# Two-branch recurrence and windowed-attention block with gated merge and embedding residual

A Trainium2 kernel in raw Bass, and a series of changes to it. Each change is traced through the code, then its result is given.

Weights stream through a ring of three slots: SP loads a unit, scalar copies a high part into `w_hi`, vector subtracts it to give `w_lo`, and tensor runs three matmuls per tile and raises `unit_done`. Eight heads of 18 units produce `z_a` and `z_b`, which go to `z_dram`; a merge phase gates them into `y_dram`; four `out_group` trips add the residual into `x2g` and write the transposed `x2t` to `x2t_dram`; four `ple_group` trips form the output. Pool brings pairs of tiles back from DRAM into the two slots of `back`, where scalar and vector split them into `z_hi` and `z_lo`, and later into `act_hi` and `act_lo`. PSUM is held as `mm_ps` with three banks and `ax_ps` with five. Counting semaphores, raised by `then_inc` and awaited by `wait_ge`, are all that orders the queues.

## The inputs

The reference program's inputs, by name, type and shape:

~~~text
x: float32 [1, 512, 2048]
p: float32 [1, 1, 512, 256]
norm_g: float32 [1, 2048]
w_in: float32 [1, 2048, 13312]
hgrn_lb: float32 [1, 2, 1024]
hgrn_onorm: float32 [1, 128]
na_qnorm: float32 [1, 128]
na_knorm: float32 [1, 128]
na_rpb: float32 [1, 8, 15, 31]
w_branch_a: float32 [1, 1024, 2048]
w_branch_b: float32 [1, 1024, 2048]
w_out: float32 [1, 2048, 2048]
ple_norm: float32 [1, 2048]
w_ple_gate: float32 [1, 2048, 2048]
w_ple: float32 [1, 256, 2048]
~~~

## The kernel

This version passes the check below. Parts that the changes do not touch are left out, as marked.

~~~python
from contextlib import ExitStack
import concourse.bass as bass
from concourse import mybir
ALU = mybir.AluOpType
ACT = mybir.ActivationFunctionType
F32 = mybir.dt.float32
F32R = mybir.dt.float32r
U32 = mybir.dt.uint32
AX = mybir.AxisListType
P = 128
RING = 3
AHEAD = 2
GRID_W, KH, KW = 64, 8, 16
CHUNK = 128
LEVELS = (64, 32, 16, 8)
BASE = 8
NL = len(LEVELS) + 2
EPS, F_MIN, NEG = 1e-6, 1e-6, -1e30
HQ, HF, HB, HI, HG, NQ, NK, NV, NG = range(9)
def build_kernel(nc, x, p, norm_g, w_in, hgrn_lb, hgrn_onorm, na_qnorm, na_knorm, na_rpb,
                 w_branch_a, w_branch_b, w_out, ple_norm, w_ple_gate, w_ple, out):
    S, D = x.shape[1], x.shape[2]
    HW = w_branch_a.shape[1]
    H = HW // P
    PLE = p.shape[3]
    NT, KT, PT = S // P, D // P, PLE // P
    NR, NC = 2 * KH - 1, 2 * KW - 1
    ROWS = S // GRID_W
    assert S == 512 and D == 2048 and H == 8 and ROWS == KH and PT == 2
    SCALE = float(P) ** -0.5
    COL = [0, 2 * HW, 3 * HW, HW, 4 * HW, 5 * HW, 6 * HW, 7 * HW, 8 * HW]
    MA, MB = 9 * HW, 9 * HW + D
    NU = 18
    U_MERGE = H * NU
    U_OUT = U_MERGE + 6 * KT
    U_PLE = U_OUT + 6 * 4
    U_END = U_PLE + 6 * 4
    OUT_KT = [3, 3, 3, 3, 2, 2]
    DREAD = {HQ: 1, HG: 2, NQ: 3, NK: 4, NG: 5}
# ... lines 40 to 49 left out
    z_dram = nc.dram_tensor("z_dram", [2 * H, P, S], F32, kind="Internal").ap()
    y_dram = nc.dram_tensor("y_dram", [KT, P, S], F32, kind="Internal").ap()
    x2_dram = nc.dram_tensor("x2_dram", [4, P, NT * 512], F32, kind="Internal").ap()
    x2t_dram = nc.dram_tensor("x2t_dram", [KT, P, S], F32, kind="Internal").ap()
    rpb_dram = nc.dram_tensor("rpb_dram", [H, GRID_W * NR * P], F32, kind="Internal").ap()
    with ExitStack() as ctx:
        ctx.enter_context(nc.allow_non_contiguous_dma(reason="norm weights, one element per partition"))
        def sb(name, shape, dt=F32, where=ctx):
            return where.enter_context(nc.sbuf_tensor(name, shape, dt))
        def sem(name):
            return ctx.enter_context(nc.semaphore(name))
# ... lines 61 to 78 left out
        mm_ps = ctx.enter_context(nc.psum_tensor("mm_ps", [P, 3, 512], F32))
        ax_ps = ctx.enter_context(nc.psum_tensor("ax_ps", [P, 5, 512], F32))
# ... lines 81 to 168 left out
        POOL_STEPS = 12 + 2 * (2 * len(LEVELS) + 2)
        block = ctx.enter_context(nc.Block())
        class Units:
            def __init__(self, first, step=0, r=0):
                self.first, self.step, self.r = first, step, r
# ... lines 174 to 187 left out
        def split_hi(act, us, i, width=1024):
            s = us.slot(i)
            act.wait_ge(raw_ready[s], us.fills(i) * 16)
            if us.reuses(i):
                act.wait_ge(unit_done, us.num(i) - (RING - 1))
            nc.scalar.activation(w_hi[:, s, 0:width], w_raw[:, s, 0:width], ACT.Copy).then_inc(hi_done, 1)
        def split_lo(dve, us, i, width=1024):
            s = us.slot(i)
            dve.wait_ge(hi_done, us.num(i) + 1)
            if us.reuses(i):
                dve.wait_ge(unit_done, us.num(i) - (RING - 1))
            nc.vector.tensor_tensor(w_lo[:, s, 0:width], w_raw[:, s, 0:width],
                                    w_hi[:, s, 0:width].bitcast(F32), ALU.subtract).then_inc(lo_done, 1)
        def out_width(i):
            return OUT_KT[i % 6] * 512
# ... lines 203 to 214 left out
        ST = [dict(q=slice(CHUNK, S), k=slice(0, S - CHUNK)), dict(q=slice(0, S - CHUNK), k=slice(CHUNK, S))]
        FEED = [[0, 1, 2], [3, 2, 1]]
# ... lines 217 to 219 left out
        def acc(t):
            return mm_ps[:, t, :] if t < 3 else ax_ps[:, 0, :]
# ... lines 222 to 229 left out
        def _(sp):
# ... lines 231 to 235 left out
            def head(h):
                us = Units(0, NU, h)
                for i in range(NU):
                    if isinstance(h, int) and i < 2:
                        continue
                    load_w(sp, us, i, win_v[:, 8 * (i % 2):8 * (i % 2) + 8, bass.ds(h * P + COL[i // 2], P)])
                    if i == 7 and not isinstance(h, int):
                        sp.wait_ge(normed, 3 * h)
                        sp.dma_start(z_dram[bass.ds(h - 1, 1)].rearrange("a p s -> p (a s)"), z_a[:, :]).then_inc(za_stored, 16)
                    if i == 10:
                        if isinstance(h, int):
                            sp.wait_ge(rpb_out, 16 * H)
                            sp.wait_ge(h_lo, KT)
                        else:
                            sp.wait_ge(s_biased, 4 * h)
                        for r2 in range(2):
                            src = rpb_rows(h, r2)
                            dst = bias[r2 * GRID_W:(r2 + 1) * GRID_W, :].rearrange("c (d j) -> c d j", j=GRID_W)
                            sp.dma_start(dst, src).then_inc(bias_in, 16)
                    if i == 13 and not isinstance(h, int):
                        sp.wait_ge(zb_ready, h)
                        sp.dma_start(z_dram[bass.ds(h + (H - 1), 1)].rearrange("a p s -> p (a s)"), z_b[:, :]).then_inc(zb_stored, 16)
# ... lines 258 to 286 left out
            def out_group(c, is_first=False):
                us = Units(U_OUT, 6, c)
                for i, kn in enumerate(OUT_KT):
                    k = sum(OUT_KT[:i])
                    load_w(sp, us, i, wo_v[:, k:k + kn, bass.ds(c * 512, 512)])
                    if is_first and i == 1:
                        store_y(KT - 2)
                    if is_first and i == 3:
                        store_y(KT - 1)
                if not is_first:
                    sp.wait_ge(x2_ready, 4 * c)
                    sp.dma_start(x2_dram[bass.ds(c - 1, 1)].rearrange("a p s -> p (a s)"),
                                 x2g[:, :, :].rearrange("p t j -> p (t j)")).then_inc(x2_stored, 16)
                    sp.wait_ge(x2t_ready, 4 * c)
                    sp.dma_start(x2t_dram[bass.ds(4 * c - 4, 4)].rearrange("f p s -> p f s"),
                                 x2t[:, :, :]).then_inc(x2t_stored, 16)
                sp.dma_start(xg[:, :, :], x_v[:, :, bass.ds(c * 512, 512)]).then_inc(xg_in, 16)
                sp.dma_start(pn_c[:, :], pn_v[bass.ds(c, 1)].rearrange("c p f -> p (c f)")).then_inc(pn_in, 16)
# ... lines 305 to 316 left out
            def store_out(c):
                for t in range(NT):
                    sp.wait_ge(res_ready, 4 * c + (t + 1))
                    sp.dma_start(out_v[:, t, bass.ds(c * 512, 512)], res[:, t, :]).then_inc(out_stored, 16)
            def ple_group(c, is_first=False):
                us = Units(U_PLE, 6, c)
                for i in range(6):
                    ple_unit(us, i, c)
                if is_first:
                    sp.wait_ge(x2_ready, 16)
                    sp.wait_ge(x2_stored, 16 * 3)
                    sp.wait_ge(x2_last, 16)
                else:
                    store_out(c - 1)
                sp.dma_start(xg[:, :, :].rearrange("p t j -> p (t j)"),
                             x2_dram[bass.ds(c, 1)].rearrange("a p s -> p (a s)")).then_inc(x2_in, 16)
# ... lines 333 to 338 left out
        def _(pool):
# ... lines 340 to 401 left out
            def head(h):
                for d in range(2):
                    key_scale(h, d)
                    key_sides(h, d)
                pool.wait_ge(bias_in, 32 * h + 32)
                v = bias[:, :].rearrange("p (d j) -> p d j", j=GRID_W)
                w = m_win[:, :].rearrange("p (a j) -> p a j", a=1).to_broadcast([P, NR - 1, GRID_W])
                nc.gpsimd.tensor_tensor(v, v, w, ALU.add).then_inc(bias_ready, 1)
# ... lines 410 to 416 left out
            pool.wait_ge(za_stored, 16 * (H - 1))
            pool.wait_ge(zb_stored, 16 * (H - 1))
            pool.wait_ge(za_last, 16)
            pool.wait_ge(zb_last, 16)
            for q in range(H):
                if q >= 2:
                    pool.wait_ge(z_lo_done, 2 * (q - 1))
                pool.dma_start(back[:, q % 2], z_dram[2 * q:2 * q + 2].rearrange("f p s -> p f s")).then_inc(z_in[q % 2], 16)
            def bring(n, src):
                if n >= 2:
                    pool.wait_ge(a_lo_done, 2 * (n - 1))
                q = n % (KT // 2)
                pool.dma_start(back[:, n % 2], src[2 * q:2 * q + 2].rearrange("f p s -> p f s")).then_inc(a_in[n % 2], 16)
            pool.wait_ge(unit_done, U_OUT - 4)
            for n in range(KT // 2):
                pool.wait_ge(y_stored, 16 * (KT - 3 if n < KT // 2 - 2 else KT - 2 if n < KT // 2 - 1 else KT))
                bring(n, y_dram)
            pool.wait_ge(y_ready, KT)
            pool.dma_start(p_in[:, :, :], p_v).then_inc(p_landed, 16)
            for n in range(KT // 2, KT):
                if n == KT // 2:
                    pool.wait_ge(unit_done, U_PLE)
                    pool.wait_ge(x2t_stored, 16 * 3)
                if n == KT // 2 + 1:
                    pool.wait_ge(x2_ready, 16)
                    pool.dma_start(x2_dram[3], x2g[:, :, :].rearrange("p t j -> p (t j)")).then_inc(x2_last, 16)
                    pool.wait_ge(x2t_ready, 16)
                    pool.dma_start(x2t_dram[12:16].rearrange("f p s -> p f s"), x2t[:, :, :]).then_inc(x2t_last, 16)
                if n == KT - 2:
                    pool.wait_ge(x2t_last, 16)
                bring(n, x2t_dram)
            pool.wait_ge(x2_last, 16)
        @block.scalar
        def _(act):
            A = nc.scalar.activation
            act.wait_ge(eps_ready, 1)
            for t in range(NT):
                act.wait_ge(x_ready[t], 16)
                if t:
                    act.wait_ge(x_sumsq, t)
                A(x_sq[:, :], x_in[:, t, :], ACT.Square, accum_out=stat[:, 0, t:t + 1]).then_inc(x_sumsq, 1)
                act.wait_ge(x_sumsq, t + 1)
                A(stat[:, 1, t:t + 1], stat[:, 0, t:t + 1], ACT.Sqrt, bias=eps_c[:, :], scale=1.0 / D).then_inc(x_root, 1)
            split_hi(act, Units(0), 0)
            split_hi(act, Units(0), 1)
            act.wait_ge(const_in, 64)
            for k in range(KT):
                act.wait_ge(h_turned, k + 1)
                A(act_hi[:, k, :], ax_ps[:, k % 5, :], ACT.Copy, scale=norm_c[:, k:k + 1]).then_inc(h_hi, 1)
            act.wait_ge(lb_step, 1)
            A(lb_col[:, 2, :], lb_col[:, 1, :], ACT.Exp).then_inc(lb_step, 1)
            def chain(h, d):
                act.wait_ge(forget, 4 * h + (2 * d + 2))
                A(logf[:, d, :], logf[:, d, :], ACT.Ln).then_inc(log_ready, 1)
                if not (isinstance(h, int) and d == 0):
                    act.wait_ge(intra_done, 2 * h + d)
                for l in range(NL):
                    act.wait_ge(dif_ready, 12 * h + (6 * d + l + 1))
                    e = dif[:, l % 2, :]
                    if l < len(LEVELS):
                        for side, sign in (("q", 1.0), ("k", -1.0)):
                            last = A(halves(lev[:, l, :], LEVELS[l], d, side), halves(e, LEVELS[l], d, side),
                                     ACT.Exp, scale=sign)
                    elif l == len(LEVELS):
                        A(base_q[:, :], e, ACT.Exp)
                        last = A(base_k[:, :], e, ACT.Exp, scale=-1.0)
                    else:
                        if not isinstance(h, int):
                            act.wait_ge(o_done, h)
                        v = cum[:, d, :].rearrange("p (c u) -> p c u", u=CHUNK)
                        r = (CHUNK - 1) * (1 - d)
                        A(tot[:, d, :], v[:, :, r], ACT.Exp)
                        A(st_q[:, d, ST[d]["q"]], cum[:, d, ST[d]["q"]], ACT.Exp)
                        last = A(st_k[:, ST[d]["k"]], dif[:, l % 2, ST[d]["k"]], ACT.Exp, scale=-1.0)
                    last.then_inc(dec_ready, 1)
            def keys_t(h, d):
                act.wait_ge(intra_done, 2 * h + (d + 1))
                if not (isinstance(h, int) and d == 0):
                    act.wait_ge(upd_done, 2 * h + d)
                A(st_kt[:, :], ax_ps[:, 3, 0:3 * P], ACT.Copy).then_inc(kt_ready, 1)
            def root(h, m):
                act.wait_ge(ms_done, 3 * h + (m + 1))
# ... lines 499 to 501 left out
            def tile(h, j):
                ps = mm_ps[:, j % 3, :]
                act.wait_ge(unit_done, NU * h + (2 * j + 2))
                if j in (HF, HB):
                    A(logf[:, j - HF, :], ps, ACT.Sigmoid)
# ... lines 507 to 520 left out
            def late(i, g):
                if i == 0:
                    root(g, 2)
                    tile(g, NG)
                    act.wait_ge(vt_done, 2 * g + 2)
                    A(n_v[:, :], ax_ps[:, 3, :], ACT.Copy).then_inc(val_ready, 1)
                if 1 <= i <= 4:
                    t = i - 1
# ... lines 529 to 531 left out
                if 3 <= i <= 6:
                    t = i - 3
                    act.wait_ge(pt_done, 4 * g + (t + 1))
                    if t >= 2:
                        act.wait_ge(pv_done, 4 * g + (t - 1))
                    A(prob_t[:, t % 2, :], ax_ps[:, 2 + t % 2, :], ACT.Copy).then_inc(pt_ready, 1)
            def head(h):
                us = Units(0, NU, h)
                for i in range(NU):
                    split_hi(act, us, i + AHEAD)
                    if not isinstance(h, int):
                        late(i, h - 1)
                    if i == 9:
                        keys_t(h, 0)
                    if i == 12:
                        keys_t(h, 1)
                    if i == 10:
                        act.wait_ge(vt_done, 2 * h + 1)
                        A(val[:, :], ax_ps[:, 3, :], ACT.Copy).then_inc(val_ready, 1)
                    if i in (14, 16):
                        root(h, (i - 14) // 2)
                    if i == 16:
                        act.wait_ge(o_done, h + 1)
                        act.wait_ge(ms_done, 3 * h + 2)
                        A(sqr[:, :], ax_ps[:, 4, :], ACT.Square).then_inc(osq_ready, 1)
                    if i % 2 == 0 and i >= 2:
                        tile(h, i // 2 - 1)
                    if i == 5:
                        chain(h, 0)
                    if i == 9:
                        chain(h, 1)
            head(0)
            with act.Fori(1, H) as h:
                head(h)
            def merge_gate(n, b, slot, done):
                act.wait_ge(unit_done, done)
                if not (isinstance(n, int) and n < 2):
                    act.wait_ge(y_ready, n - 1)
                A(g_ab[:, slot, b, :], mm_ps[:, b, :], ACT.Sigmoid).then_inc(gate_ready, 1)
            us = Units(U_MERGE)
            for i in range(8):
                split_hi(act, us, i + AHEAD)
                late(i, H - 1)
                if i in (2, 4):
                    merge_gate(0, i // 2 - 1, 0, us.num(i))
                if i == 6:
                    merge_gate(1, 0, 1, us.num(i))
            def merge_pair(r, is_first=False):
                us = Units(U_MERGE + 8, 12, r)
                for i in range(12):
                    split_hi(act, us, i + AHEAD)
                    if is_first and i == 0:
                        for k in range(2 * H):
                            act.wait_ge(z_in[k // 2 % 2], 16 * (k // 4 + 1))
                            A(z_hi[:, k, :], back[:, k // 2 % 2, k % 2, :], ACT.Copy).then_inc(z_hi_done, 1)
                    if i in (0, 4, 6, 10):
                        n, b, s = {0: (1, 1, 1), 4: (2, 0, 0), 6: (2, 1, 0), 10: (3, 0, 1)}[i]
                        merge_gate(r * 2 + n, b, s, us.num(i))
            merge_pair(0, is_first=True)
            with act.Fori(1, KT // 2 - 1) as r:
                merge_pair(r)
            def act_hi_tiles(k0, k1, phase):
                for k in range(k0, k1):
                    n = phase * (KT // 2) + k // 2
                    act.wait_ge(a_in[n % 2], 16 * (n // 2 + 1))
                    A(act_hi[:, k, :], back[:, n % 2, k % 2, :], ACT.Copy).then_inc(a_hi_done, 1)
            us = Units(U_OUT - 4)
            for i in range(4):
                split_hi(act, us, i + AHEAD, 1024 if i < 2 else out_width(i - 2))
                if i == 0:
                    merge_gate(KT - 1, 1, 1, us.num(0))
                    act.wait_ge(unit_done, U_OUT - 4)
                act_hi_tiles(4 * i, min(4 * i + 4, 14), 0)
            act_hi_tiles(14, KT, 0)
            def squares(c):
                for t in range(NT):
                    act.wait_ge(x2_ready, 4 * c + (t + 1))
                    if not (isinstance(c, int) and c == 0 and t == 0):
                        act.wait_ge(x2_sq, 4 * c + t)
                    if t == 0 and not (isinstance(c, int) and c == 0):
                        act.wait_ge(ss_sum, c + 1)
                    A(junk[:, :], x2g[:, t, :], ACT.Square, accum_out=ssq[:, t:t + 1]).then_inc(x2_sq, 1)
            def turn_out(c):
                act.wait_ge(pn_in, 16 * c + 16)
                for f in range(4):
                    act.wait_ge(x2_turned, 4 * c + (f + 1))
                    A(x2t[:, f, :], ax_ps[:, 1 + f, :], ACT.Copy, scale=pn_c[:, f:f + 1]).then_inc(x2t_ready, 1)
            def out_group(c, is_first=False):
                us = Units(U_OUT, 6, c)
                for i in range(6):
                    if i == 4 and isinstance(c, int) and c == 3:
                        act.wait_ge(pw_raw, 16)
                    split_hi(act, us, i + AHEAD, out_width(i + AHEAD))
                    if is_first and i == 1:
                        for k in range(PT):
                            act.wait_ge(p_turned, k + 1)
                            A(p_hi[:, k, :], ax_ps[:, 1 + k, :], ACT.Copy).then_inc(p_hi_done, 1)
                    if not is_first and i == 1:
                        turn_out(c - 1)
                if not is_first:
                    act.wait_ge(x2t_stored, 16 * c)
                squares(c)
            out_group(0, is_first=True)
            with act.Fori(1, 3) as c:
                out_group(c)
            out_group(3)
            turn_out(3)
            act.wait_ge(ss_sum, 5)
            A(stat[:, 1, :], stat[:, 3, :], ACT.Sqrt, bias=eps_c[:, :], scale=1.0 / D).then_inc(rstd_root, 1)
            act.wait_ge(unit_done, U_PLE)
            act_hi_tiles(0, KT, 1)
            def ple_group(c, is_last=False):
                us = Units(U_PLE, 6, c)
                for i in range(6):
                    if not (is_last and i + AHEAD >= 6):
                        if i == 4:
                            act.wait_ge(pw_raw, 16 * c + 32)
                        split_hi(act, us, i + AHEAD, 1536)
                act.wait_ge(rstd_ready, 1)
                for t in range(NT):
                    acc_full(act, us, c + 4, t)
                    if not (isinstance(c, int) and c == 0):
                        act.wait_ge(res_ready, 4 * c - 3 + t)
                    A(g_sig[:, t, :], acc(t), ACT.Sigmoid, scale=stat[:, 2, t:t + 1]).then_inc(g_ready, 1)
            ple_group(0)
            with act.Fori(1, 3) as c:
# ... lines 658 to 660 left out
        def _(dve):
            TT, STT, TS = nc.vector.tensor_tensor, nc.vector.scalar_tensor_tensor, nc.vector.tensor_scalar
            nc.vector.memset(eps_c[:, :], EPS).then_inc(eps_ready, 1)
            for t in range(NT):
                dve.wait_ge(x_root, t + 1)
                nc.vector.reciprocal(stat[:, 2, t:t + 1], stat[:, 1, t:t + 1]).then_inc(x_recip, 1)
                dve.wait_ge(x_recip, t + 1)
                TS(x_in[:, t, :], x_in[:, t, :], stat[:, 2, t:t + 1], None, ALU.mult).then_inc(x_normed, 1)
            split_lo(dve, Units(0), 0)
            split_lo(dve, Units(0), 1)
# ... lines 671 to 677 left out
            dve.wait_ge(lb_step, 2)
            nc.vector.reciprocal(lb_col[:, 3, :], lb_col[:, 2, :]).then_inc(lb_step, 1)
            dve.wait_ge(lb_step, 3)
            TT(lb_col[:, 0, :], lb_col[:, 2, :], lb_col[:, 3, :], ALU.mult).then_inc(lb_step, 1)
# ... lines 682 to 693 left out
            def chain(h, d):
                dve.wait_ge(log_ready, 2 * h + (d + 1))
                f, c = logf[:, d, :], cum[:, d, :]
                if d:
                    f, c = f[:, ::-1], c[:, ::-1]
                nc.vector.tensor_tensor_scan(c, reset[:, :], f, 0.0, ALU.mult, ALU.add).then_inc(cum_ready, 1)
                dve.wait_ge(cum_ready, 2 * h + (d + 1))
                def distance(l):
                    if not (isinstance(h, int) and d == 0 and l < 2):
                        dve.wait_ge(dec_ready, 12 * h + (6 * d + l - 1))
                    v, ref, w = reference(cum[:, d, :], l, d)
                    TT(dif[:, l % 2, :].rearrange("p (b w) -> p b w", w=w), v, ref, ALU.subtract).then_inc(dif_ready, 1)
                def query_side(l):
                    dve.wait_ge(dec_ready, 12 * h + (6 * d + l + 1))
                    if l < len(LEVELS):
                        o, q = (halves(v, LEVELS[l], d, "q") for v in (lev[:, l, :], qry[:, :]))
                    elif l == len(LEVELS):
                        o, q = base_q[:, :], qry[:, :]
                    else:
                        o, q = st_q[:, d, ST[d]["q"]], qry[:, ST[d]["q"]]
                    TT(o, o, q, ALU.mult).then_inc(q_side, 1)
                distance(0)
                distance(1)
                for l in range(NL):
                    query_side(l)
                    if l + 2 < NL:
                        distance(l + 2)
            def products(h, d):
                def place(l, o, k, s):
                    dve.wait_ge(pool_step, POOL_STEPS)
                    if l:
                        dve.wait_ge(att_part[l - 1], 2 * h + (d + 1))
                    else:
                        dve.wait_ge(intra_done, 2 * h + (d + 1))
                        if not isinstance(h, int):
                            dve.wait_ge(o_done, h)
                    nc.vector.copy_predicated(o, k, s).then_inc(att_part[l] if l < len(LEVELS) else att_ready, 1)
                for l, m in enumerate(LEVELS):
                    nb = CHUNK // (2 * m)
                    hq = 1 - d
                    o = att[:, d, :].rearrange("p (t b h u) -> p t b h u", t=NT, h=2, u=m)[:, :, :, hq, :]
                    s = ax_ps[:, l // 2, (l % 2) * 256:(l % 2) * 256 + 256].rearrange("p (t b u) -> p t b u", t=NT, u=m)
                    k = m_lev[:, d, l, :].bitcast(U32).rearrange("p (a b u) -> p a b u", a=1, u=m).to_broadcast([P, NT, nb, m])
                    place(l, o, k, s)
                o = att[:, d, :].rearrange("p (t u) -> p t u", t=NT)
                s = ax_ps[:, 2, :].rearrange("p (t u) -> p t u", t=NT)
                k = m_base[:, d, :].bitcast(U32).rearrange("p (a u) -> p a u", a=1).to_broadcast([P, NT, CHUNK])
                place(len(LEVELS), o, k, s)
            def states(h, d):
                dve.wait_ge(upd_done, 2 * h + (d + 1))
                if not isinstance(h, int):
                    dve.wait_ge(o_done, h)
                for n in range(3):
                    u = ax_ps[:, 4, n * P:(n + 1) * P]
                    if n == 0:
                        nc.vector.tensor_copy(state[:, d, 0, :], u).then_inc(state_ready, 1)
                    else:
                        dve.wait_ge(state_ready, 6 * h + (3 * d + n))
                        ch = FEED[d][n]
                        STT(state[:, d, n, :], state[:, d, n - 1, :], tot[:, d, ch:ch + 1], u,
                            ALU.mult, ALU.add).then_inc(state_ready, 1)
            def normalise(h, m):
                dve.wait_ge(root_ready, 3 * h + (m + 1))
                nc.vector.reciprocal(rms[:, :], rms[:, :]).then_inc(rinv_ready, 1)
                dve.wait_ge(rinv_ready, 3 * h + (m + 1))
                v = (n_q, n_k, z_a)[m][:, :]
                TT(v, v, rms[:, :], ALU.mult).then_inc(normed, 1)
            def tile(h, j):
                ps = mm_ps[:, j % 3, :]
                dve.wait_ge(unit_done, NU * h + (2 * j + 2))
                dve.wait_ge(tile_act, 9 * h + (j + 1))
                if j in (NQ, NK):
# ... lines 766 to 772 left out
            def late(i, g):
# ... lines 774 to 776 left out
                if 1 <= i <= 4:
# ... lines 778 to 786 left out
                    dve.wait_ge(s_biased, 4 * g + (t + 1))
                    nc.vector.tensor_reduce(soft[:, 0, t:t + 1], prob[:, t % 2, :], AX.X, ALU.max).then_inc(s_max, 1)
                    dve.wait_ge(s_max, 4 * g + (t + 1))
                    TS(soft[:, 1, t:t + 1], soft[:, 0, t:t + 1], -1.0, None, ALU.mult).then_inc(s_neg, 1)
                if 2 <= i <= 5:
                    t = i - 2
                    dve.wait_ge(e_done, 4 * g + (t + 1))
                    nc.vector.reciprocal(soft[:, 3, t:t + 1], soft[:, 2, t:t + 1]).then_inc(e_recip, 1)
                    dve.wait_ge(e_recip, 4 * g + (t + 1))
                    TS(prob[:, t % 2, :], prob[:, t % 2, :], soft[:, 3, t:t + 1], None, ALU.mult).then_inc(p_ready, 1)
                if i == 7:
                    dve.wait_ge(pv_done, 4 * g + 4)
                    TT(z_b[:, :], ax_ps[:, 4, :], n_gate[:, :], ALU.mult).then_inc(zb_ready, 1)
            def head(h):
                us = Units(0, NU, h)
                for i in range(NU):
                    split_lo(dve, us, i + AHEAD)
                    if not isinstance(h, int):
                        late(i, h - 1)
                    if i == 2 and isinstance(h, int):
                        dve.wait_ge(pool_step, POOL_STEPS)
                        nc.vector.memset(att[:, :, :], 0.0).then_inc(att_zero, 1)
                        dve.wait_ge(att_zero, 1)
                    if i in (2, 10, 12, 14):
                        tile(h, i // 2 - 1)
# ... lines 812 to 814 left out
                        else:
                            dve.wait_ge(key_ready, 2 * h)
                        TS(low_h[:, :], low[:, bass.ds(h, 1), :].rearrange("p a c -> p (a c)"), 1.0, None,
                           ALU.mult).then_inc(low_ready, 1)
                    if i in (4, 6):
                        forget_gate(h, i // 2 - 2)
                    if i == 9:
                        products(h, 0)
                    if i == 12:
                        products(h, 1)
                    if i in (5, 9):
                        chain(h, i // 9)
                    if i == 17 and not isinstance(h, int):
                        dve.wait_ge(zb_stored, 16 * h)
                    if i == 11:
                        states(h, 0)
                    if i == 14:
                        states(h, 1)
                        normalise(h, 0)
                    if i == 16:
                        dve.wait_ge(osq_ready, h + 1)
                        if not isinstance(h, int):
                            dve.wait_ge(za_stored, 16 * h)
                        STT(z_a[:, :], ax_ps[:, 4, :], cols[:, 0:1], gate[:, :], ALU.mult, ALU.mult).then_inc(za_part, 1)
                        normalise(h, 1)
            head(0)
            with dve.Fori(1, H) as h:
                head(h)
            def merge_y(n, slot, us, i):
                dve.wait_ge(gate_ready, 2 * n + 2)
                for b in range(2):
                    dve.wait_ge(unit_done, us.num(i + b) + 1)
                    TT(g_ab[:, slot, b, :], branch_ps(slot, b), g_ab[:, slot, b, :], ALU.mult).then_inc(y_part, 1)
                dve.wait_ge(y_part, 2 * n + 2)
                if not (isinstance(n, int) and n == 0):
                    dve.wait_ge(y_stored, 16 * n)
                TT(y_out[:, :], g_ab[:, slot, 0, :], g_ab[:, slot, 1, :], ALU.add).then_inc(y_ready, 1)
            us = Units(U_MERGE)
            for i in range(8):
                split_lo(dve, us, i + AHEAD)
                late(i, H - 1)
            def merge_pair(r, is_first=False):
                us = Units(U_MERGE + 8, 12, r)
                for i in range(12):
                    split_lo(dve, us, i + AHEAD)
                    if is_first and i == 0:
                        for k in range(2 * H):
                            dve.wait_ge(z_hi_done, k + 1)
                            TT(z_lo[:, k, :], back[:, k // 2 % 2, k % 2, :], z_hi[:, k, :].bitcast(F32),
                               ALU.subtract).then_inc(z_lo_done, 1)
# ... lines 865 to 867 left out
            with dve.Fori(1, KT // 2 - 1) as r:
                merge_pair(r)
            def act_lo_tiles(k0, k1, phase):
                for k in range(k0, k1):
                    n = phase * (KT // 2) + k // 2
                    dve.wait_ge(a_hi_done, phase * KT + k + 1)
                    TT(act_lo[:, k, :], back[:, n % 2, k % 2, :], act_hi[:, k, :].bitcast(F32),
                       ALU.subtract).then_inc(a_lo_done, 1)
            us = Units(U_OUT - 4)
            for i in range(4):
                split_lo(dve, us, i + AHEAD, 1024 if i < 2 else out_width(i - 2))
                if i == 2:
                    merge_y(KT - 2, 0, us, 0)
                act_lo_tiles(4 * i, min(4 * i + 4, 14), 0)
            merge_y(KT - 1, 1, us, 2)
            act_lo_tiles(14, KT, 0)
            def running_sum(c):
                dve.wait_ge(x2_sq, 4 * c)
                dve.wait_ge(ss_sum, c)
                TT(stat[:, 3, :], stat[:, 3, :], ssq[:, :], ALU.add).then_inc(ss_sum, 1)
            def residual(c, us):
                dve.wait_ge(xg_in, 16 * c + 16)
                if not (isinstance(c, int) and c == 0):
                    dve.wait_ge(x2_stored, 16 * c)
                    dve.wait_ge(x2_turned, 4 * c)
                for t in range(NT):
                    acc_full(dve, us, c, t)
                    TT(x2g[:, t, :], acc(t), xg[:, t, :], ALU.add).then_inc(x2_ready, 1)
            def out_group(c, is_first=False):
                us = Units(U_OUT, 6, c)
                for i in range(6):
                    split_lo(dve, us, i + AHEAD, out_width(i + AHEAD))
                    if is_first and i == 1:
                        for k in range(PT):
                            dve.wait_ge(p_hi_done, k + 1)
                            TT(p_lo[:, k, :], ax_ps[:, 1 + k, :], p_hi[:, k, :].bitcast(F32),
                               ALU.subtract).then_inc(p_lo_done, 1)
                    if not is_first and i == 1:
                        running_sum(c)
                residual(c, us)
            nc.vector.memset(stat[:, 3, :], 0.0).then_inc(ss_sum, 1)
            out_group(0, is_first=True)
            with dve.Fori(1, 4) as c:
                out_group(c)
            running_sum(4)
            dve.wait_ge(rstd_root, 1)
            nc.vector.reciprocal(stat[:, 2, :], stat[:, 1, :]).then_inc(rstd_ready, 1)
            act_lo_tiles(0, KT, 1)
            def ple_group(c, is_last=False):
                us = Units(U_PLE, 6, c)
                for i in range(6):
                    if not (is_last and i + AHEAD >= 6):
                        split_lo(dve, us, i + AHEAD, 1536)
                    if i == 1:
                        if not (isinstance(c, int) and c == 0):
                            dve.wait_ge(res_ready, 4 * c)
                        for t in range(NT):
                            dve.wait_ge(unit_done, us.num(1))
                            nc.vector.tensor_copy(p_w[:, t, :], ax_ps[:, 1 + t, :]).then_inc(pw_ready, 1)
                dve.wait_ge(x2_in, 16 * c + 16)
                dve.wait_ge(pw_ready, 4 * c + 4)
                if not (isinstance(c, int) and c == 0):
                    dve.wait_ge(out_stored, 64 * c)
                for t in range(NT):
                    dve.wait_ge(g_ready, 4 * c + (t + 1))
                    TT(p_w[:, t, :], p_w[:, t, :], g_sig[:, t, :], ALU.mult).then_inc(gp_ready, 1)
                    dve.wait_ge(gp_ready, 4 * c + (t + 1))
                    TT(res[:, t, :], p_w[:, t, :], xg[:, t, :], ALU.add).then_inc(res_ready, 1)
# ... lines 936 to 940 left out
        def _(pe):
            MM = nc.tensor.matmul
            def turn_h(k):
# ... lines 944 to 947 left out
                mm.then_inc(h_turned, 1)
            def columns(us, i, bank, k0, kn, start, stop, m_hi, m_lo, first=False):
                pe.wait_ge(lo_done, us.num(i) + 1)
                s = us.slot(i)
                for k in range(kn):
                    if first:
                        if k0 + k + 4 < KT:
                            turn_h(k0 + k + 4)
                        pe.wait_ge(h_lo, k0 + k + 1)
                    wh, wl = w_hi[:, s, k * P:(k + 1) * P], w_lo[:, s, k * P:(k + 1) * P]
                    MM(bank, wh, m_hi[:, k0 + k, :], start=start and k == 0, stop=False)
                    MM(bank, wh, m_lo[:, k0 + k, :], start=False, stop=False)
                    mm = MM(bank, wl, m_hi[:, k0 + k, :], start=False, stop=stop and k == kn - 1)
                mm.then_inc(unit_done, 1)
            def tile_free(h, j):
                if isinstance(h, int) and h == 0 and j < 3:
# ... lines 964 to 1092 left out
            with pe.Fori(1, H) as h:
                head(h)
            def gates(us, i, n, after_heads=False):
                for b in range(2):
                    if after_heads:
# ... lines 1098 to 1110 left out
            def branch(us, i, n, slot):
                for b in range(2):
# ... lines 1113 to 1116 left out
                    elif b == 0:
                        pe.wait_ge(y_part, 2 * n - 2)
                    columns(us, i + b, branch_ps(slot, b), H * b, H, True, True, z_hi, z_lo)
            def merge_pair(r):
# ... lines 1121 to 1130 left out
            def rows(us, i, terms, last):
                pe.wait_ge(lo_done, us.num(i) + 1)
                s = us.slot(i)
                for t in range(NT):
                    for (w, a_h, a_l, o, start, stop) in terms(t):
                        wh, wl = w_hi[:, s, w * 512:(w + 1) * 512], w_lo[:, s, w * 512:(w + 1) * 512]
                        MM(o, a_h, wh, start=start, stop=False)
                        MM(o, a_l, wh, start=False, stop=False)
                        mm = MM(o, a_h, wl, start=False, stop=stop)
                    if last is not None and t < NT - 1:
                        mm.then_inc(last, 1)
                mm.then_inc(unit_done, 1)
            def turn_x2(c):
                pe.wait_ge(x2_ready, 4 * c + 4)
                pe.wait_ge(p_lo_done, PT)
                for f in range(4):
                    for t in range(NT):
                        mm = nc.tensor.transpose(ax_ps[:, 1 + f, t * P:(t + 1) * P], x2g[:, t, f * P:(f + 1) * P], ident[:, :])
                    mm.then_inc(x2_turned, 1)
            def out_group(c, is_first=False):
                us = Units(U_OUT, 6, c)
                for i, kn in enumerate(OUT_KT):
                    k0 = sum(OUT_KT[:i])
                    if i == 0 and is_first:
                        pe.wait_ge(gate_ready, 2 * KT)
                        pe.wait_ge(y_part, 2 * KT)
                    def terms(t):
                        if i == 0 and not is_first:
                            pe.wait_ge(x2_ready, 4 * c + (t - 3))
                        for k in range(kn):
                            if is_first and t == 0:
                                pe.wait_ge(a_lo_done, k0 + k + 1)
                            a = (k0 + k, slice(t * P, (t + 1) * P))
                            yield k, act_hi[:, a[0], a[1]], act_lo[:, a[0], a[1]], acc(t), k0 + k == 0, k0 + k == KT - 1
                    rows(us, i, terms, acc_done if i == 5 else None)
                    if i == 0 and is_first:
                        pe.wait_ge(p_landed, 16)
                        for k in range(PT):
                            for t in range(NT):
                                mm = nc.tensor.transpose(ax_ps[:, 1 + k, t * P:(t + 1) * P], p_in[:, t, k * P:(k + 1) * P], ident[:, :])
                            mm.then_inc(p_turned, 1)
                    if i == 0 and not is_first:
                        turn_x2(c - 1)
            out_group(0, is_first=True)
            with pe.Fori(1, 4) as c:
                out_group(c)
            turn_x2(3)
            def ple_group(c, is_first=False):
                us = Units(U_PLE, 6, c)
                for i in range(6):
                    def terms(t):
                        tok = slice(t * P, (t + 1) * P)
                        if i == 0:
                            if is_first:
                                pe.wait_ge(x2t_ready, 13 + t)
                            else:
                                pe.wait_ge(pw_ready, 4 * c + (t - 3))
                                pe.wait_ge(g_ready, 4 * c + (t - 3))
                            for k in range(PT):
                                yield k, p_hi[:, k, tok], p_lo[:, k, tok], ax_ps[:, 1 + t, :], k == 0, k == PT - 1
                        for k in ([0] if i == 0 else range(3 * i - 2, 3 * i + 1)):
                            if is_first and t == 0:
                                pe.wait_ge(a_lo_done, KT + k + 1)
                            w = PT if i == 0 else k - (3 * i - 2)
                            yield w, act_hi[:, k, tok], act_lo[:, k, tok], acc(t), k == 0, k == KT - 1
                    rows(us, i, terms, acc_done if i == 5 else None)
            ple_group(0, is_first=True)
            with pe.Fori(1, 4) as c:
                ple_group(c)
INPUTS = ["x", "p", "norm_g", "w_in", "hgrn_lb", "hgrn_onorm", "na_qnorm", "na_knorm", "na_rpb",
          "w_branch_a", "w_branch_b", "w_out", "ple_norm", "w_ple_gate", "w_ple"]
def kernel(**inputs):
    import numpy as np
    import concourse.bacc as bacc
    from concourse.bass_utils import run_bass_kernel_spmd
    nc = bacc.Bacc("TRN2", target_bir_lowering=False, num_devices=1)
    arrays, args = {}, []
    for name in INPUTS:
        a = np.ascontiguousarray(inputs[name])
        arrays[f"in_{name}"] = a
        args.append(nc.dram_tensor(f"in_{name}", a.shape, mybir.dt.from_np(a.dtype), kind="ExternalInput").ap())
    shape = np.asarray(inputs["x"]).shape
    args.append(nc.dram_tensor("out_0", shape, F32, kind="ExternalOutput").ap())
# ... lines 1214 to 1217 left out
~~~

## The check

Each version is built for the chip and then run in the instruction-level simulator with its race detector on. The run must end, and the outputs must be finite and agree with the reference within bounds. A version can fail by a data race (a PSUM bank conflict among them), a semaphore race, a deadlock, NaN or inf, wrong values, a read of memory that it has not written, or a refusal by the build. The simulator fills memory that was never written with NaN and refuses most reads of bytes that still belong to an earlier tile.

## Change 1, to the kernel above

~~~diff
--- before.py
+++ after.py
@@ -1163,8 +1163,9 @@
                             a = (k0 + k, slice(t * P, (t + 1) * P))
                             yield k, act_hi[:, a[0], a[1]], act_lo[:, a[0], a[1]], acc(t), k0 + k == 0, k0 + k == KT - 1
                     rows(us, i, terms, acc_done if i == 5 else None)
-                    if i == 0 and is_first:
+                    if i == 2 and is_first:
                         pe.wait_ge(p_landed, 16)
+                        pe.wait_ge(y_part, 2 * KT)
                         for k in range(PT):
                             for t in range(NT):
                                 mm = nc.tensor.transpose(ax_ps[:, 1 + k, t * P:(t + 1) * P], p_in[:, t, k * P:(k + 1) * P], ident[:, :])
@@ -1174,26 +1175,28 @@
             out_group(0, is_first=True)
             with pe.Fori(1, 4) as c:
                 out_group(c)
-            turn_x2(3)
             def ple_group(c, is_first=False):
                 us = Units(U_PLE, 6, c)
                 for i in range(6):
                     def terms(t):
                         tok = slice(t * P, (t + 1) * P)
+                        if i == 0 and not is_first:
+                            pe.wait_ge(pw_ready, 4 * c + (t - 3))
+                            pe.wait_ge(g_ready, 4 * c + (t - 3))
                         if i == 0:
-                            if is_first:
-                                pe.wait_ge(x2t_ready, 13 + t)
-                            else:
-                                pe.wait_ge(pw_ready, 4 * c + (t - 3))
-                                pe.wait_ge(g_ready, 4 * c + (t - 3))
                             for k in range(PT):
                                 yield k, p_hi[:, k, tok], p_lo[:, k, tok], ax_ps[:, 1 + t, :], k == 0, k == PT - 1
+                            if is_first:
+                                pe.wait_ge(x2_ready, 13 + t)
                         for k in ([0] if i == 0 else range(3 * i - 2, 3 * i + 1)):
                             if is_first and t == 0:
                                 pe.wait_ge(a_lo_done, KT + k + 1)
                             w = PT if i == 0 else k - (3 * i - 2)
                             yield w, act_hi[:, k, tok], act_lo[:, k, tok], acc(t), k == 0, k == KT - 1
                     rows(us, i, terms, acc_done if i == 5 else None)
+                    if is_first and i == 1:
+                        pe.wait_ge(pw_ready, 4)
+                        turn_x2(3)
             ple_group(0, is_first=True)
             with pe.Fori(1, 4) as c:
                 ple_group(c)
~~~

On the tensor queue, the change moves the `p_in` transposes behind unit 2 of the first `out_group` and `turn_x2(3)` behind unit 1 of `ple_group(0)`, adjusting the waits around both. Two things are to be checked: whether the `p_in` transposes enter `ax_ps` banks with no pending reader, and whether the `a_lo_done` counts awaited ahead of `turn_x2(3)` can be reached without its `x2_turned` increments.

The transposes write `ax_ps[:, 1 + k, ...]` for k below 2, banks 1 and 2, while `acc(3)` is bank 0. Each `merge_y` reads `branch_ps` and adds 2 to `y_part`; sixteen give 32, which unit 0 and the moved transposes both await. Units 0 to 2 need `lo_done` 243, and the splits for indices 2 and 3 stand ahead of the `p_turned` and `p_hi_done` waits. The first place holds.

In `ple_group(0)`, unit 0 reaches `pe.wait_ge(a_lo_done, KT + k + 1)`, 17; phase 0 left 16. The next increment is in `act_lo_tiles(0, KT, 1)`, on vector behind `dve.wait_ge(rstd_root, 1)`. The Sqrt raising `rstd_root` is on scalar behind `turn_out(3)`, which waits for `x2_turned` 13. `turn_x2(0)` to `turn_x2(2)` gave 12; the thirteenth is in `turn_x2(3)`, on tensor behind units 0 and 1.

Unit 1 holds another knot: `a_lo_done` 20 needs `bring(9)`, which Pool holds for `x2t_ready` 16. Unit 0 stops first, with tensor, vector and scalar waiting in a ring.

Verdict: it deadlocks.

Result: the version deadlocked.

~~~text
DeadlockException: Deadlock detected!
simulate(): machine quiescent with 58 timeline(s) still parked — deadlock:
  core 0 I-1937: parked on SemWait { wait: SyncWait { sync_type: semaphore, id: 197, ant_name: Some("x2_turned"), wait_mode: sem_ge_imm, wait_value: Some(13), wait_reg: None }, receive_overhead_ns: 8 }
  core 0 I-1939: parked on DeviceAcquire { device: Engine { engine: Activation, component: WAIT_STAGE }, role: OTHER, parts: DeviceParts { mask: 65535, mode: 0 } }
  core 0 I-1941: parked on DeviceAcquire { device: Engine { engine: Activation, component: WAIT_STAGE }, role: OTHER, parts: DeviceParts { mask: 65535, mode: 0 } }
  core 0 I-1943: parked on DeviceAcquire { device: Engine { engine: Activation, component: WAIT_STAGE }, role: OTHER, parts: DeviceParts { mask: 65535, mode: 0 } }
[cut]
~~~

## Change 2, to the kernel above

~~~diff
--- before.py
+++ after.py
@@ -427,22 +427,19 @@
                     pool.wait_ge(a_lo_done, 2 * (n - 1))
                 q = n % (KT // 2)
                 pool.dma_start(back[:, n % 2], src[2 * q:2 * q + 2].rearrange("f p s -> p f s")).then_inc(a_in[n % 2], 16)
-            pool.wait_ge(unit_done, U_OUT - 4)
             for n in range(KT // 2):
                 pool.wait_ge(y_stored, 16 * (KT - 3 if n < KT // 2 - 2 else KT - 2 if n < KT // 2 - 1 else KT))
                 bring(n, y_dram)
             pool.wait_ge(y_ready, KT)
             pool.dma_start(p_in[:, :, :], p_v).then_inc(p_landed, 16)
+            pool.wait_ge(x2t_stored, 16 * 3)
             for n in range(KT // 2, KT):
-                if n == KT // 2:
-                    pool.wait_ge(unit_done, U_PLE)
-                    pool.wait_ge(x2t_stored, 16 * 3)
-                if n == KT // 2 + 1:
+                if n == KT // 2 + 2:
                     pool.wait_ge(x2_ready, 16)
                     pool.dma_start(x2_dram[3], x2g[:, :, :].rearrange("p t j -> p (t j)")).then_inc(x2_last, 16)
+                if n == KT - 2:
                     pool.wait_ge(x2t_ready, 16)
                     pool.dma_start(x2t_dram[12:16].rearrange("f p s -> p f s"), x2t[:, :, :]).then_inc(x2t_last, 16)
-                if n == KT - 2:
                     pool.wait_ge(x2t_last, 16)
                 bring(n, x2t_dram)
             pool.wait_ge(x2_last, 16)
@@ -568,6 +565,10 @@
                 if not (isinstance(n, int) and n < 2):
                     act.wait_ge(y_ready, n - 1)
                 A(g_ab[:, slot, b, :], mm_ps[:, b, :], ACT.Sigmoid).then_inc(gate_ready, 1)
+            def z_hi_tiles(k0, k1):
+                for k in range(k0, k1):
+                    act.wait_ge(z_in[k // 2 % 2], 16 * (k // 4 + 1))
+                    A(z_hi[k // H][:, k % H, :], back[:, k // 2 % 2, k % 2, :], ACT.Copy).then_inc(z_hi_done, 1)
             us = Units(U_MERGE)
             for i in range(8):
                 split_hi(act, us, i + AHEAD)
@@ -613,6 +614,8 @@
                     A(junk[:, :], x2g[:, t, :], ACT.Square, accum_out=ssq[:, t:t + 1]).then_inc(x2_sq, 1)
             def turn_out(c):
                 act.wait_ge(pn_in, 16 * c + 16)
+                if not (isinstance(c, int) and c == 0):
+                    act.wait_ge(x2t_stored, 16 * c)
                 for f in range(4):
                     act.wait_ge(x2_turned, 4 * c + (f + 1))
                     A(x2t[:, f, :], ax_ps[:, 1 + f, :], ACT.Copy, scale=pn_c[:, f:f + 1]).then_inc(x2t_ready, 1)
@@ -628,8 +631,6 @@
                             A(p_hi[:, k, :], ax_ps[:, 1 + k, :], ACT.Copy).then_inc(p_hi_done, 1)
                     if not is_first and i == 1:
                         turn_out(c - 1)
-                if not is_first:
-                    act.wait_ge(x2t_stored, 16 * c)
                 squares(c)
             out_group(0, is_first=True)
             with act.Fori(1, 3) as c:
~~~

The change drops two `unit_done` waits from the Pool queue, issues the `x2_last` and `x2t_last` stores later, moves the `x2t_stored` wait into `turn_out`, and defines an uncalled `z_hi_tiles`. Two things are to be checked: whether every `bring` into `back` follows the last reads of its slot, and whether every `x2t` overwrite and `x2t_dram` read follows the store it depends on.

`bring(0)` and `bring(1)` fill slots last given `z_dram` pairs 6 and 7, after `y_stored` 208, thirteen tiles. `merge_y` for tile 12 waits for `gate_ready` 26, which scalar raises in trip 5 of `merge_pair`, step 6, after `unit_done` 218. Unit 217 needs `lo_done` 218, and that `split_lo` stands on vector behind the sixteen `z_lo` subtractions, each after its `z_hi` copy. VectorE's queue is strict FIFO (the Trainium skill, "PSUM — Partial Sum Buffer"), so both slots were read. Each later `bring(n)` waits for `a_lo_done` at `2 * (n - 1)`, which covers the tiles of n - 2.

`turn_out(c)` overwrites group c - 1; c stores of 16 have been made by then, and the new line awaits `16 * c`. Pool awaits `x2t_stored` 48, rows 0 to 11, exactly what `bring(8)` to `bring(13)` read. Rows 12 to 15 leave at n = 14 after `x2t_ready` 16, and `x2t_last` is awaited before `bring(14)`. The brings ahead of the two delayed stores await `a_lo_done` 24 at most, the tiles of `bring(11)` and earlier, so neither store waits on itself. Scalar's `act.wait_ge(unit_done, U_PLE)` still guards `act_hi`.

Verdict: it passes the check.

Result: the version passed the check.

## Change 3, to the kernel above

~~~diff
--- before.py
+++ after.py
@@ -880,7 +880,6 @@
                     merge_y(KT - 2, 0, us, 0)
                 act_lo_tiles(4 * i, min(4 * i + 4, 14), 0)
             merge_y(KT - 1, 1, us, 2)
-            act_lo_tiles(14, KT, 0)
             def running_sum(c):
                 dve.wait_ge(x2_sq, 4 * c)
                 dve.wait_ge(ss_sum, c)
@@ -898,6 +897,8 @@
                 for i in range(6):
                     split_lo(dve, us, i + AHEAD, out_width(i + AHEAD))
                     if is_first and i == 1:
+                        act_lo_tiles(14, KT, 0)
+                    if is_first and i == 3:
                         for k in range(PT):
                             dve.wait_ge(p_hi_done, k + 1)
                             TT(p_lo[:, k, :], ax_ps[:, 1 + k, :], p_hi[:, k, :].bitcast(F32),
@@ -909,11 +910,9 @@
             out_group(0, is_first=True)
             with dve.Fori(1, 4) as c:
                 out_group(c)
+            act_lo_tiles(0, 4, 1)
             running_sum(4)
-            dve.wait_ge(rstd_root, 1)
-            nc.vector.reciprocal(stat[:, 2, :], stat[:, 1, :]).then_inc(rstd_ready, 1)
-            act_lo_tiles(0, KT, 1)
-            def ple_group(c, is_last=False):
+            def ple_group(c, is_first=False, is_last=False):
                 us = Units(U_PLE, 6, c)
                 for i in range(6):
                     if not (is_last and i + AHEAD >= 6):
~~~

On the vector queue, the change defers `act_lo_tiles(14, KT, 0)` and the `p_lo` split, puts `act_lo_tiles(0, 4, 1)` before `running_sum(4)`, and deletes the `rstd_ready` reciprocal and `act_lo_tiles(0, KT, 1)`. Two things are to be checked: whether `a_hi_done` can pass `KT` before `running_sum(4)` raises `ss_sum`, and whether `rstd_ready` and `a_lo_done` reach every value awaited.

Scalar queues `act.wait_ge(ss_sum, 5)`, then the Sqrt into `stat[:, 1, :]`, then `act_hi_tiles(0, KT, 1)`. Phase 0 leaves `a_hi_done` at 16, so its seventeenth increment lies behind that wait. `ss_sum` gets 1 from the memset of `stat[:, 3, :]` and 1 from each of `running_sum(1)` to `running_sum(3)`, which is 4; the fifth belongs to `running_sum(4)`. Vector now queues `act_lo_tiles(0, 4, 1)` ahead of it, and the first tile waits for `phase * KT + k + 1`, 17. Vector waits for scalar's seventeenth tile while scalar waits for vector's fifth sum, and neither queue can pass.

A second fault lies further on. `act.wait_ge(rstd_ready, 1)` rested on the deleted reciprocal with `.then_inc(rstd_ready, 1)`. The `act_lo_tiles` calls now give 16 in phase 0 and 4 in phase 1, 20, while unit 5 of `ple_group(0)` awaits 32. The circle is met first, because both queues stop before `ple_group`. The deferred phase 0 tiles need only `a_hi_done` 15 and 16, which scalar supplies earlier.

Verdict: it deadlocks.

Result: the version deadlocked.

~~~text
DeadlockException: Deadlock detected!
simulate(): machine quiescent with 45 timeline(s) still parked — deadlock:
  core 0 I-1945: parked on SemWait { wait: SyncWait { sync_type: semaphore, id: 196, ant_name: Some("ss_sum"), wait_mode: sem_ge_imm, wait_value: Some(5), wait_reg: None }, receive_overhead_ns: 8 }
  core 0 I-1947: parked on DeviceAcquire { device: Engine { engine: Activation, component: WAIT_STAGE }, role: OTHER, parts: DeviceParts { mask: 65535, mode: 0 } }
  core 0 I-3200: parked on SemWait { wait: SyncWait { sync_type: semaphore, id: 186, ant_name: Some("a_hi_done"), wait_mode: sem_ge_imm, wait_value: Some(17), wait_reg: None }, receive_overhead_ns: 7 }
  core 0 I-3202: parked on DeviceAcquire { device: Engine { engine: DVE, component: WAIT_STAGE }, role: OTHER, parts: DeviceParts { mask: 65535, mode: 0 } }
[cut]
~~~

## Change 4, to the kernel above

~~~diff
--- before.py
+++ after.py
@@ -613,6 +613,8 @@
                     A(junk[:, :], x2g[:, t, :], ACT.Square, accum_out=ssq[:, t:t + 1]).then_inc(x2_sq, 1)
             def turn_out(c):
                 act.wait_ge(pn_in, 16 * c + 16)
+                if not (isinstance(c, int) and c == 0):
+                    act.wait_ge(x2t_stored, 16 * c)
                 for f in range(4):
                     act.wait_ge(x2_turned, 4 * c + (f + 1))
                     A(x2t[:, f, :], ax_ps[:, 1 + f, :], ACT.Copy, scale=pn_c[:, f:f + 1]).then_inc(x2t_ready, 1)
@@ -628,8 +630,6 @@
                             A(p_hi[:, k, :], ax_ps[:, 1 + k, :], ACT.Copy).then_inc(p_hi_done, 1)
                     if not is_first and i == 1:
                         turn_out(c - 1)
-                if not is_first:
-                    act.wait_ge(x2t_stored, 16 * c)
                 squares(c)
             out_group(0, is_first=True)
             with act.Fori(1, 3) as c:
~~~

The change moves the scalar queue's `x2t_stored` wait from before `squares` in `out_group` to the head of `turn_out`, for every group except a literal 0. Two things are to be checked: whether `16 * c` covers the store of the group that `turn_out(c)` overwrites in `x2t`, and whether that store can complete without work queued behind the moved wait.

`turn_out(c)` writes `x2t` with group c, over group c - 1. SP stores group c - 1 in its `out_group(c)`, adding 16 to `x2t_stored`, so c stores precede the write and `16 * c` counts all of them. The calls are `turn_out(c - 1)` at step 1 of each later group and `turn_out(3)` at the end, awaiting 0, 16, 32 and 48. SP issues the next store only after `x2t_ready` `4 * c + 4`, which this `turn_out` raises, so two stores never share the count in flight, the hazard the Trainium skill's "DMA: Bandwidth & Descriptors" describes.

Store c needs three things. Its six loads precede it on SP, and scalar's split of index 5 at step 3 of `out_group(c)` already awaited the sixth. `x2_ready` `4 * c` was awaited by `squares(c - 1)`. `x2t_ready` `4 * c` came from `turn_out(c - 1)`. All three lie ahead of the moved wait on scalar. `squares` reads `x2g` and writes `junk` and `ssq`, so it needs no store of `x2t`.

Verdict: it passes the check.

Result: the version passed the check.

## Change 5, on top of change 4

~~~diff
--- before.py
+++ after.py
@@ -1163,8 +1163,9 @@
                             a = (k0 + k, slice(t * P, (t + 1) * P))
                             yield k, act_hi[:, a[0], a[1]], act_lo[:, a[0], a[1]], acc(t), k0 + k == 0, k0 + k == KT - 1
                     rows(us, i, terms, acc_done if i == 5 else None)
-                    if i == 0 and is_first:
+                    if i == 2 and is_first:
                         pe.wait_ge(p_landed, 16)
+                        pe.wait_ge(y_part, 2 * KT)
                         for k in range(PT):
                             for t in range(NT):
                                 mm = nc.tensor.transpose(ax_ps[:, 1 + k, t * P:(t + 1) * P], p_in[:, t, k * P:(k + 1) * P], ident[:, :])
@@ -1174,26 +1175,28 @@
             out_group(0, is_first=True)
             with pe.Fori(1, 4) as c:
                 out_group(c)
-            turn_x2(3)
             def ple_group(c, is_first=False):
                 us = Units(U_PLE, 6, c)
                 for i in range(6):
                     def terms(t):
                         tok = slice(t * P, (t + 1) * P)
+                        if i == 0 and not is_first:
+                            pe.wait_ge(pw_ready, 4 * c + (t - 3))
+                            pe.wait_ge(g_ready, 4 * c + (t - 3))
                         if i == 0:
-                            if is_first:
-                                pe.wait_ge(x2t_ready, 13 + t)
-                            else:
-                                pe.wait_ge(pw_ready, 4 * c + (t - 3))
-                                pe.wait_ge(g_ready, 4 * c + (t - 3))
                             for k in range(PT):
                                 yield k, p_hi[:, k, tok], p_lo[:, k, tok], ax_ps[:, 1 + t, :], k == 0, k == PT - 1
+                            if is_first:
+                                pe.wait_ge(x2_ready, 13 + t)
                         for k in ([0] if i == 0 else range(3 * i - 2, 3 * i + 1)):
                             if is_first and t == 0:
                                 pe.wait_ge(a_lo_done, KT + k + 1)
                             w = PT if i == 0 else k - (3 * i - 2)
                             yield w, act_hi[:, k, tok], act_lo[:, k, tok], acc(t), k == 0, k == KT - 1
                     rows(us, i, terms, acc_done if i == 5 else None)
+                    if is_first and i == 1:
+                        pe.wait_ge(pw_ready, 4)
+                        turn_x2(3)
             ple_group(0, is_first=True)
             with pe.Fori(1, 4) as c:
                 ple_group(c)
~~~

The change has the tensor queue transpose `p_in` after unit 2 of the first `out_group`, and run `turn_x2(3)` after unit 1 of `ple_group(0)`, whose first unit now waits on `x2_ready`. Two things are to be checked: whether `act_lo` tiles for units 0 and 1 can be produced before `x2t_ready` reaches 16, and whether `ax_ps` banks 1 to 4 are free at each rewrite.

Unit 0 of `ple_group(0)` uses tile k = 0 and awaits `a_lo_done` 17; unit 1 uses k = 1 to 3 and awaits up to 20. Phase 0 ends at 16. `act_lo_tiles(0, KT, 1)` stands on vector behind `dve.wait_ge(rstd_root, 1)`. Scalar raises `rstd_root` after `turn_out(3)`, which passes `x2t_stored` 48 and then awaits `x2_turned` 13. Three calls, `turn_x2(0)` to `turn_x2(2)`, have raised 12, and `turn_x2(3)` now follows unit 1 on tensor. Tensor at 17 waits for vector, vector for scalar, scalar for tensor.

Banks 1 to 4 are guarded. The `p_in` transposes follow `y_part` 32. Unit 0's rewrite follows `lo_done` 265, whose `split_hi` is queued behind `turn_out(2)`. `turn_x2(3)` follows `pw_ready` 4, the four `p_w` copies.

Two more faults lie beyond unit 0's stop. Tiles 2 and 3 need `bring(9)`, held on Pool for `x2t_ready` 16, and the `p_w` copies are queued behind all sixteen phase 1 tiles. Tensor stops at 17 before reaching either.

Verdict: it deadlocks.

Result: the version deadlocked.

~~~text
DeadlockException: Deadlock detected!
simulate(): machine quiescent with 58 timeline(s) still parked — deadlock:
  core 0 I-1936: parked on SemWait { wait: SyncWait { sync_type: semaphore, id: 197, ant_name: Some("x2_turned"), wait_mode: sem_ge_imm, wait_value: Some(13), wait_reg: None }, receive_overhead_ns: 8 }
  core 0 I-1938: parked on DeviceAcquire { device: Engine { engine: Activation, component: WAIT_STAGE }, role: OTHER, parts: DeviceParts { mask: 65535, mode: 0 } }
  core 0 I-1940: parked on DeviceAcquire { device: Engine { engine: Activation, component: WAIT_STAGE }, role: OTHER, parts: DeviceParts { mask: 65535, mode: 0 } }
  core 0 I-1942: parked on DeviceAcquire { device: Engine { engine: Activation, component: WAIT_STAGE }, role: OTHER, parts: DeviceParts { mask: 65535, mode: 0 } }
[cut]
~~~

## Change 6, on top of change 4

~~~diff
--- before.py
+++ after.py
@@ -796,6 +796,8 @@
                     TS(prob[:, t % 2, :], prob[:, t % 2, :], soft[:, 3, t:t + 1], None, ALU.mult).then_inc(p_ready, 1)
                 if i == 7:
                     dve.wait_ge(pv_done, 4 * g + 4)
+                    if not (isinstance(g, int) and g == 0):
+                        dve.wait_ge(zb_stored, 16 * g)
                     TT(z_b[:, :], ax_ps[:, 4, :], n_gate[:, :], ALU.mult).then_inc(zb_ready, 1)
             def head(h):
                 us = Units(0, NU, h)
@@ -824,8 +826,6 @@
                         products(h, 1)
                     if i in (5, 9):
                         chain(h, i // 9)
-                    if i == 17 and not isinstance(h, int):
-                        dve.wait_ge(zb_stored, 16 * h)
                     if i == 11:
                         states(h, 0)
                     if i == 14:
~~~

The change moves the vector queue's `zb_stored` wait from step 17 of `head` to step 7 of `late`, just before the write of `z_b`. Two things are to be checked: whether `16 * g` counts every store of `z_b` that must precede head `g`'s write, including `late(7, H - 1)` after the loop, and whether those stores can complete without work queued behind the wait.

`late(7, g)` writes `z_b` for head g. SP stores it in `head(g + 1)` at `i == 13`, after `zb_ready` reaches g + 1, adding 16 to `zb_stored`. Before head g's write the stores made are those of heads 0 to g - 1, g of them, so `16 * g` counts them all. Inside the loop g is h - 1, awaiting 0 for h = 1 up to 96 for h = 7. `late(7, H - 1)` after the loop awaits 112, the seven stores made for h = 1 to 7. The next store waits for `zb_ready` g + 1, raised by the write itself, so no later store adds to the count.

Store g stands on SP in `head(g)`, ahead of the load for `i == 14`. Vector split unit 14 of `head(g)` at step 12 of that head, and `split_lo` awaits `hi_done`, whose `split_hi` awaits that load in `raw_ready`. So SP has issued the store before vector arrives at the wait, and `zb_ready` g came from `late(7, g - 1)`. DMA engines do not wait on semaphores (the Trainium skill, "DMA: Bandwidth & Descriptors"), so the store completes unaided.

Verdict: it passes the check.

Result: the version passed the check.

## Change 7, on top of change 2

~~~diff
--- before.py
+++ after.py
@@ -614,8 +614,6 @@
                     A(junk[:, :], x2g[:, t, :], ACT.Square, accum_out=ssq[:, t:t + 1]).then_inc(x2_sq, 1)
             def turn_out(c):
                 act.wait_ge(pn_in, 16 * c + 16)
-                if not (isinstance(c, int) and c == 0):
-                    act.wait_ge(x2t_stored, 16 * c)
                 for f in range(4):
                     act.wait_ge(x2_turned, 4 * c + (f + 1))
                     A(x2t[:, f, :], ax_ps[:, 1 + f, :], ACT.Copy, scale=pn_c[:, f:f + 1]).then_inc(x2t_ready, 1)
@@ -631,6 +629,8 @@
                             A(p_hi[:, k, :], ax_ps[:, 1 + k, :], ACT.Copy).then_inc(p_hi_done, 1)
                     if not is_first and i == 1:
                         turn_out(c - 1)
+                if not is_first:
+                    act.wait_ge(x2t_stored, 16 * c)
                 squares(c)
             out_group(0, is_first=True)
             with act.Fori(1, 3) as c:
~~~

The change takes the `x2t_stored` wait out of `turn_out` and places it before `squares` in every `out_group` but the first. Two things are to be checked: whether each `turn_out` call, including `turn_out(3)` after the last group, overwrites `x2t` only after the previous group's store, and whether that store can complete while `squares(c)` is held behind the wait.

Scalar calls `turn_out(c - 1)` at step 1 of `out_group(c)`, overwriting group c - 2 in `x2t`. For c above 1 the preceding `out_group(c - 1)` awaits `x2t_stored` at `16 * (c - 1)`, the stores of groups 0 to c - 2, before its `squares`. For c = 1 nothing was stored and nothing is overwritten. `out_group(3)` has `is_first` False, so it awaits 48, groups 0 to 2, before `turn_out(3)` overwrites group 2. Pool stores the last group after `x2t_ready` 16, when the final `turn_out` has finished.

SP's store of group c - 1 follows its six loads, `sp.wait_ge(x2_ready, 4 * c)` and `sp.wait_ge(x2t_ready, 4 * c)`. Scalar's split of index 5 at step 3 awaited the sixth load. `squares(c - 1)` awaited `x2_ready` up to `4 * c`. `turn_out(c - 1)` at step 1 adds the four increments that take `x2t_ready` to `4 * c`. Each stands ahead of the new wait on scalar, and `squares(c)` raises only `x2_sq`, which the store does not await. The store completes while `squares(c)` is held.

Verdict: it passes the check.

Result: the version passed the check.
